# A change to a kernel

A Trainium2 kernel in raw Bass. Each change is traced through the code before it is run; then its result is given, and at the end why.

## The inputs

From the reference program:

~~~python
D_MODEL = 1024
BATCH = 1
SEQ = 128
DEPTH = 2
DEC_BATCH = 1
DEC_SEQ = 256
PAST_LEN = 128
GRID_W = 64
EPS = 1e-6
CONV_CH = 512
CONV_WIDTH = 31
N_Q_HEADS = 8
N_KV_HEADS = 2
Q_PER_KV = N_Q_HEADS // N_KV_HEADS
HEAD_DIM = 128
Q_BLOCK = 128
ROPE_THETA = 10000.0
ATTN_WIDTH = N_Q_HEADS * HEAD_DIM
KV_WIDTH = N_KV_HEADS * HEAD_DIM
IN0_WIDTH = 2 * CONV_CH + ATTN_WIDTH + 2 * KV_WIDTH
OUT0_WIDTH = CONV_CH + ATTN_WIDTH
SPLIT0 = [CONV_CH, 2 * CONV_CH, 2 * CONV_CH + ATTN_WIDTH, 2 * CONV_CH + ATTN_WIDTH + KV_WIDTH]
RET_HEADS = 8
RET_DK = 128
RET_DV = 256
RET_CHUNK = 128
RET_QK_WIDTH = RET_HEADS * RET_DK
RET_V_WIDTH = RET_HEADS * RET_DV
IN1_WIDTH = 2 * RET_QK_WIDTH + 3 * RET_V_WIDTH
SPLIT1 = [RET_QK_WIDTH, 2 * RET_QK_WIDTH, 2 * RET_QK_WIDTH + RET_V_WIDTH, 2 * RET_QK_WIDTH + 2 * RET_V_WIDTH]
N_GROUPS = 4
EXPERTS_PER_GROUP = 4
N_EXPERTS = N_GROUPS * EXPERTS_PER_GROUP
EXPERT_FF = 512
TOP_K = 2
~~~

The reference program's inputs, by name, type and shape:

~~~text
x_prompt: float32 [1, 128, 1024]
x_sample: float32 [1, 256, 1024]
cache_k0: float32 [1, 2, 128, 128]
cache_v0: float32 [1, 2, 128, 128]
state_ret_fwd1: float32 [1, 8, 128, 256]
state_ret_bwd1: float32 [1, 8, 128, 256]
c: float32 [1, 1024]
c_ctx: float32 [1024]
norm_mix_g0: float32 [1024]
mod_w0: float32 [1024, 6144]
mod_b0: float32 [6144]
in_w0: float32 [1024, 2560]
conv_w0: float32 [31, 512]
conv_b0: float32 [512]
conv_norm_g0: float32 [512]
conv_norm_b0: float32 [512]
q_norm_g0: float32 [128]
k_norm_g0: float32 [128]
out_w0: float32 [1536, 1024]
norm_ffn_g0: float32 [1024]
moe_grp_w0: float32 [1024, 4]
moe_grp_b0: float32 [4]
moe_rtr_w0: float32 [4, 1024, 4]
moe_rtr_b0: float32 [4, 4]
moe_w_gate0: float32 [16, 1024, 512]
moe_w_up0: float32 [16, 1024, 512]
moe_w_down0: float32 [16, 512, 1024]
norm_mix_g1: float32 [1024]
mod_w1: float32 [1024, 6144]
mod_b1: float32 [6144]
in_w1: float32 [1024, 8192]
ret_decay_fwd1: float32 [8]
ret_decay_bwd1: float32 [8]
out_w1: float32 [2048, 1024]
norm_ffn_g1: float32 [1024]
moe_grp_w1: float32 [1024, 4]
moe_grp_b1: float32 [4]
moe_rtr_w1: float32 [4, 1024, 4]
moe_rtr_b1: float32 [4, 4]
moe_w_gate1: float32 [16, 1024, 512]
moe_w_up1: float32 [16, 1024, 512]
moe_w_down1: float32 [16, 512, 1024]
final_norm_g: float32 [1024]
~~~

## The kernel

This version passes the check below. Parts that the changes do not touch are left out, as marked.

~~~python
from contextlib import ExitStack
import numpy as np
import concourse.bass as bass
from concourse import mybir
F32 = mybir.dt.float32
I32 = mybir.dt.int32
U32 = mybir.dt.uint32
ALU = mybir.AluOpType
ACT = mybir.ActivationFunctionType
AX = mybir.AxisListType.X
P = 128
D = 1024
KD = D // P
TT = 3
NT = TT * P
# ... lines 16 to 34 left out
PAIRS = NE // 2
FF = 512
CAP = 64
OVC = CAP // 2
OVS = (NT - CAP) // OVC
OVG = 5
MORE = 10
DIRECT = PAIRS - 2
BY_ROWS = (4, 5)
UROWS = 2 * OVC
YROWS = (DIRECT + MORE) * P
# ... lines 46 to 88 left out
    for n in range(3 * TAPS):
        for b in range(3):
            if n == PRE_TAPS * b:
                left[b] = 0
        b = min((b for b in left if left[b] < TAPS), key=lambda b: (b == prior, left[b], b))
        order.append((b, left[b]))
        left[b] += 1
        prior = b
    return order
TAP_ORDER = plan_taps()
STREAM, PLACE = [], []
MOE_SLOTS = ((2, 3, 6, 7, 4, 0, 5, 1), (4, 6, 2, 0, 5, 7, 3, 1))
APART = NSLOT
LANDING = 6 * DIRECT - 2
TERMS, SUMS = 1, 2
HALF = 256
def moe_slots(order):
    n = len(order)
    return [order[(c if c < LANDING + n else c + 1) % n] for c in range(6 * PAIRS - 1)]
def put_moe(layer):
    places = dict(zip(range(1, 6 * PAIRS), moe_slots(MOE_SLOTS[layer])))
    places[0] = APART
    for c in [*range(1, NSLOT + 1), 0, *range(NSLOT + 1, 6 * PAIRS)]:
        STREAM.append(("moe", layer, c))
        PLACE.append(places[c])
def plan_stream():
    def put(kind, layer, chunks, slots):
        for i, c in enumerate(chunks):
            STREAM.append((kind, layer, c))
            PLACE.append(slots[i % len(slots)])
    use = [("mod", 0, c) for c in range(MODS)] + [("in", 0, 0), ("in", 0, 1)]
    for n in range(3 * TT):
        use += [("in", 0, 2 + n // TT)] + MODS_BEHIND[n]
    use += MODS_ATTENTION + [("out", 0, c) for c in (1, 2, 0)]
    first = sorted(set(use), key=use.index)
    done = {key: max(n for n, k in enumerate(use) if k == key) for key in first}
    held = [None] * 5
    for key in first:
        i = min(range(5), key=lambda i: -1 if held[i] is None else done[held[i]])
        held[i] = key
        put(key[0], key[1], [key[2]], [i])
    put_moe(0)
    seen = []
    for kind, step, _ in RET:
        key = ("in", 1, step) if kind == "job" else ("out", 1, step) if kind == "out" else None
        if key and key not in seen:
            seen.append(key)
    for n, (kind, layer, c) in enumerate(seen):
        put(kind, layer, [c], [TERMS if n == len(seen) - 1 else (3, 0)[n % 2]])
    put_moe(1)
plan_stream()
INDEX = {key: i for i, key in enumerate(STREAM)}
USES = [sum(PLACE[j] == PLACE[i] for j in range(i)) for i in range(len(STREAM))]
BEFORE = [max([j for j in range(i) if PLACE[j] == PLACE[i]], default=None) for i in range(len(STREAM))]
JOBS = {}
for _c, _k in ((0, CB), (1, CB), (2, TT), (3, TT), (4, TT)):
    for _t in range(_k):
        JOBS[(0, _c, _t)] = len(JOBS) + 1
for _kind, _s, _t in RET:
    if _kind == "job":
        JOBS[(1, _s, _t)] = len(JOBS) + 1
JOBS0 = 2 * CB + 3 * TT
MOD_COLS = (5, 0)
FIRST_MOD, FIRST_COLS = 6, 0
def mod_bank(g):
    return 6 + g % 2 if g < 4 else 1 + g % 2
FIRST_BANKS = ((1, 2, 3), (7, 4, 5))
GLU_BANK = ((6, 1, 2, 3), (0, 4, 5, 7))
# ... lines 157 to 163 stand in the diff
def turn_bank(s, t, half):
    if s in NORM_BANKS:
        return NORM_BANKS[s][t] + half
    if s == 0:
        return FIRST_BANKS[half][t]
    return SECOND_BANKS[t][half]
def sel_count(l, p):
    return sum(BY_ROWS[:l]) + p + 1
def rows_count(l, p):
    return sum(PAIRS - n for n in BY_ROWS[:l]) + p - BY_ROWS[l] + 1
def rows_buffer(l, p):
    return (p - BY_ROWS[l]) % 2
def rows_landed(l, p):
    pairs = [(m, q) for m in range(l + 1) for q in range(BY_ROWS[m], PAIRS) if m < l or q <= p]
    return 16 * sum(rows_buffer(*pair) == rows_buffer(l, p) for pair in pairs)
def unit_counts(l, p):
    n, d = OVS * (PAIRS * l + p), OVS * (2 * l + max(p - DIRECT, 0))
    return [n * STEPS[0][i] + d * (STEPS[1][i] - STEPS[0][i]) for i in range(3)] + [n - d, (OVS + 1) * (PAIRS * l + p)]
PLAIN = ("q0",)
STEPS1 = [st for kind, st, t in RET if kind == "job" and t == 0 and st not in PLAIN]
PAIR_NO = {st: n for n, st in enumerate(STEPS1)}
def bank_uses(ev):
    kind, st, t = ev
    if kind == "job" and st in PAIR_NO and t:
        return [("prod", st, 0), ("prod", st, 1)] if t == 1 else [("prod", st, 2)]
    return [ev] if kind in ("job", "out") else []
JOB_EVENTS = [e for e in RET if e[0] == "job"]
OUT_EVENTS = [e for e in RET if e[0] == "out"]
SHARED = [use for e in RET for use in bank_uses(e)]
ROPES = [e for e in JOB_EVENTS if e[1][0] in "qk" and e[2] > 0]
UNTIL = {e: n for n, e in enumerate(SHARED)}
COPIED = [e for e in JOB_EVENTS if e[2] == 0 or e[1] in PLAIN or (e[1][0] in "fb" and e[2] == 2)]
COPY_NO = {e: n + 1 for n, e in enumerate(COPIED)}
OUT_NO = {e: n + 1 for n, e in enumerate(OUT_EVENTS)}
ROPE_NO = {e: n + 1 for n, e in enumerate(ROPES)}
ROPED = {e: sum(r in RET[:RET.index(e)] for r in ROPES) for e in OUT_EVENTS}
LAST_JOB = JOBS[(1,) + JOB_EVENTS[-1][1:]]
def backbone_kernel(nc, x_in, cst, par, fgain, cache_k, cache_v, st_in, mod_w, in_w, out_w, w_gate,
                    w_up, w_down, y_out, new_k, new_v, st_out):
    with ExitStack() as ctx:
        def sb(name, shape, dt=F32):
            return ctx.enter_context(nc.sbuf_tensor(name, shape, dt))[:]
        def sem(name):
            return ctx.enter_context(nc.semaphore(name))
        PS = ctx.enter_context(nc.psum_tensor("PS", [P, 8, 512], F32))
        ring = sb("ring", [P, NRING * SLOT])
        x = sb("x", [P, TT, D])
        hT = sb("hT", [P, KD, NT])
        gate_row = sb("gate_row", [P, 2, D])
        C = sb("C", [P, C_ALL])
        V = sb("V", [P, V_ALL])
        cond = sb("cond", [P, KD, 32])
        modc = sb("modc", [P, 2, 48, 2])
        gain = sb("gain", [P, 4, KD, 2])
        stat = sb("stat", [P, 64])
        counts = sb("counts", [P, PAIRS], I32)
        idx = sb("idx", [P, PAIRS], U32)
        idx2 = sb("idx2", [P, 2, TT], U32)
        brow = sb("brow", [P, PAIRS], I32)
        AREA = LOW + 2 * SLOT
        area = sb("area", [P, AREA])
        ident, ones = C[:, C_ID:C_ID + P], C[:, C_ONE:C_ONE + P]
        eps = C[:, C_EPS:C_EPS + 1]
        iota_cap = C[:, C_IOTA:C_IOTA + CAP]
        def slot(i):
            if i < NRING:
                return ring[:, i * SLOT:(i + 1) * SLOT]
            o = LOW + (i - NRING) * SLOT
# ... lines 232 to 245 left out
        yd = nc.dram_tensor("yd", [YROWS + OVS * UROWS, D], F32).ap()
# ... lines 247 to 261 left out
        over = y_ov[:, 0:TT * NE * OVS].rearrange("p (a b) -> p a b", b=OVS)
        more = y_ov[:, 512:512 + PAIRS * OVS].rearrange("p (a b) -> p a b", b=OVS)
# ... lines 264 to 311 left out
        sumsq, rms, xn_ready, xnT_mm, hT_dve, hT_act, x_ready = map(sem, (
            "sumsq", "rms", "xn_ready", "xnT_mm", "hT_dve", "hT_act", "x_ready"))
# ... lines 314 to 324 left out
        sel_ready, idx_mm, idx_ready, h_stored, gath_mm, gath_copied, egate_mm, eup_mm, silu_done, hid_ready = map(sem, (
            "sel_ready", "idx_mm", "idx_ready", "h_stored", "gath_mm", "gath_copied", "egate_mm", "eup_mm", "silu_done",
            "hid_ready"))
# ... lines 328 to 342 left out
        ov_pe, ov_act, ov_dve, ov_key, ov_stored = map(sem, ("ov_pe", "ov_act", "ov_dve", "ov_key", "ov_stored"))
        ov_picks = sem("ov_picks")
# ... lines 345 to 357 left out
        def need(eng, s, value):
            if not isinstance(value, int) or value > 0:
                eng.wait_ge(s, value)
# ... lines 361 to 385 left out
        def _(sp):
# ... lines 387 to 417 left out
            for i, (kind, l, c) in enumerate(STREAM):
# ... lines 419 to 436 left out
                else:
                    if c == 0:
                        sp.wait_ge(x_ready, TT * (2 * l + 1))
                        for half, dst in enumerate((gate_row, G)):
# ... lines 441 to 454 left out
        def _(pe):
# ... lines 456 to 481 left out
            def modulation(l, chunks):
                for c in chunks:
# ... lines 484 to 486 left out
                    if part == 0:
                        need(pe, mod_copied, g if g > 1 else 0)
# ... lines 489 to 579 left out
            for n in range(3 * TT):
# ... lines 581 to 584 left out
                need(pe, qkT_copied, n - 2)
                heads = range(4 * c, 4 * c + 4) if c < 2 else range(QH, HQK)
                for i, hd in enumerate(heads):
# ... lines 588 to 595 left out
            for u in range(TT * QH + 3):
                if u < TT * QH:
                    t, hd = u // QH, u % QH
                    need(pe, exp_done, u - 1)
# ... lines 600 to 605 left out
                if 2 <= u < TT * QH + 2:
                    w = u - 2
                    pe.wait_ge(pr_ready, w + 1)
                    need(pe, prT_copied, w - 1)
# ... lines 610 to 612 left out
                if u >= 3:
# ... lines 614 to 616 left out
                    if w % 4 == 0:
                        need(pe, o_copied, w // 4)
                    tiles = [0] if t == 0 else [1, 2, 3]
                    for i, kt in enumerate(tiles):
# ... lines 621 to 666 left out
            def experts(l):
# ... lines 668 to 730 left out
                    for i in range(4):
                        mm = pe.transpose(PS[:, 4, i * P:(i + 1) * P], hid[:, i * P:(i + 1) * P], ident)
                    return mm
                def down(p):
                    W = [[], []]
                    for part in range(2):
                        w = here(6 * p + 4 + part)
                        for half in range(2):
                            for k in range(2):
                                for e in range(2):
                                    mm = pe.matmul(PS[64 * e:64 * e + 64, 5 + half, :], hidT[:, 2 * part + k, 64 * e:64 * e + 64],
                                                   w[e][k][:, half * 512:half * 512 + 512],
                                                   start=part == 0 and k == 0, stop=part == 1 and k == 1)
                            if part == 1:
                                mm.then_inc(down_mm, 1)
                        if part == 0:
                            mm.then_inc(down_half, 1)
                        W = [W[e] + w[e] for e in range(2)]
                    return W
                def gather(half, pick):
                    for i in range(4):
                        k = 4 * half + i
                        for t in range(TT):
                            mm = pe.matmul(PS[:, 2 + half, i * P:(i + 1) * P], h[:, t, k * P:(k + 1) * P],
                                           pick[:, t, :], start=t == 0, stop=t == TT - 1)
                    return mm
                def turn_picks(pick):
                    for t in range(TT):
                        mm = pe.transpose(PS[:, 7, t * P:(t + 1) * P], pick[:, t, :], ident)
                    return mm
                def scatter(p, n):
                    t, half = BACK[n]
                    return pe.matmul(PS[:, BACK_BANK[p - DIRECT][n], :], selT[:, t, :],
                                     ygate[cnd(t)][:, half * 512:half * 512 + 512], start=True, stop=True)
                def up_few(j, W):
                    for k in range(KD):
                        for half in range(2):
                            for e in range(2):
                                o = 64 * half + OVC * e
                                mm = pe.matmul(PS[o:o + OVC, j, 0:HALF], gT_few[:, k, OVC * e:OVC * e + OVC],
                                               W[e][k][:, half * HALF:half * HALF + HALF], start=k == 0, stop=k == KD - 1)
                    return mm
                def down_few(W):
                    for k in range(4):
                        for half in range(2):
                            for e in range(2):
                                o = 64 * half + OVC * e
                                mm = pe.matmul(PS[o:o + OVC, 5, :], hidT[:, k % 2, 64 * (k // 2) + OVC * e:64 * (k // 2) + OVC * e + OVC],
                                               W[e][k][:, half * 512:half * 512 + 512], start=k == 0, stop=k == 3)
                    return mm
                def unit(p, a, b, c, e, W):
                    pe.wait_ge(ov_picks, e + 1)
                    for k in range(KD):
                        for t in range(TT):
                            mm = pe.matmul(PS[:, 2, k * UROWS:(k + 1) * UROWS], h[:, t, k * P:(k + 1) * P],
                                           sel_ov[:, t, 0:UROWS], start=t == 0, stop=t == TT - 1)
                    mm.then_inc(ov_pe, 1)
                    pe.wait_ge(ov_act, b + 1)
                    if p >= DIRECT:
                        pe.wait_ge(x_added, 6 * (2 * l + p - DIRECT) + 6)
                    up_few(0, W[0:2]).then_inc(ov_pe, 1)
                    up_few(1, W[2:4]).then_inc(ov_pe, 1)
                    if p >= DIRECT:
                        pe.wait_ge(ov_dve, c + 1)
                        turn_picks(sel_ov).then_inc(ov_pe, 1)
                    pe.wait_ge(ov_dve, c + (1 if p < DIRECT else 2))
                    for i in range(2):
                        mm = pe.transpose(PS[:, 4, i * P:(i + 1) * P], hid[:, i * P:(i + 1) * P], ident)
                    mm.then_inc(ov_pe, 1)
# ... lines 800 to 814 stand in the diff
                    da, db, dc = STEPS[direct]
                    d = 2 * l + p - DIRECT
                    if p == 2:
                        pe.wait_ge(gate_copied, 4 * s + 4)
                    mm, W = up(0, p, gate_half)
                    mm.then_inc(egate_mm, 1)
                    mm, w = up(1, p, up_half)
                    mm.then_inc(eup_mm, 1)
                    W += w
                    next_tokens(p, 0)
                    if direct:
                        need(pe, x_added, 6 * d)
                        need(pe, ov_dve, c)
                        pe.wait_ge(selw_ready, d + 1)
                        turn_picks(sel).then_inc(selT_mm, 1)
                    if p == 0:
                        pe.wait_ge(counts_ready, l + 1)
                    n = pe.value_load(counts[0:1, p:p + 1], min_val=0, max_val=NT)
                    pe.wait_ge(hid_ready, g + 1)
                    hid_turn().then_inc(hidT_mm, 1)
                    next_tokens(p, 1)
                    if BY_ROWS[l] <= p + 3 < PAIRS:
                        token_rows(p + 3)
                    if p == 1:
                        gate_rows(s, (0, 1, 2, 3), [0])
                        pe.wait_ge(gath_copied, 2 * g + 4)
                        gate_rows(s, (0, 1, 2, 3), [1])
                    pe.wait_ge(hidT_copied, g + 1)
                    need(pe, y_copied, 2 * (DIRECT * l + min(p, DIRECT)))
                    need(pe, ov_act, b)
                    W += down(p)
                    if direct:
                        pe.wait_ge(selT_copied, d + 1)
                        if p == DIRECT:
                            pe.wait_ge(gath_copied, 2 * g + 4)
                        for n6 in range(2 * TT):
                            if n6 < 3 or n6 == 4:
                                pe.wait_ge(y_gated, 4 * d + (1, 2, 3, 0, 4)[n6])
                            scatter(p, n6).then_inc(scat_mm, 1)
                    with pe.If(n < CAP + 1):
                        need(pe, ov_pe, a)
                        pe.sem_inc(ov_pe, da * OVS)
                    with pe.Else():
                        if p + 1 < PAIRS:
                            pe.wait_ge(gath_copied, 2 * g + 4)
                        if direct:
                            pe.wait_ge(x_added, 6 * d + 2)
                        else:
                            pe.wait_ge(y_copied, 2 * (DIRECT * l + p) + 2)
                        with pe.Fori(0, OVS // OVG) as v:
                            with pe.If(n > v * (OVG * OVC) + CAP):
                                with pe.Fori(0, OVG) as u:
                                    with pe.If(n > v * (OVG * OVC) + u * OVC + CAP):
                                        unit(p, v * (OVG * da) + u * da + a, v * (OVG * db) + u * db + b,
                                             v * (OVG * dc) + u * dc + c, v * OVG + u + e, W)
                                    with pe.Else():
                                        pe.wait_ge(ov_pe, v * (OVG * da) + u * da + a)
                                        pe.sem_inc(ov_pe, da)
                                    pe.nop()
                            with pe.Else():
                                pe.wait_ge(ov_pe, v * (OVG * da) + a)
                                pe.sem_inc(ov_pe, OVG * da)
                            pe.nop()
                    pe.nop()
                pe.wait_ge(sel_ready, sel_count(l, 0))
                gather(0, sel).then_inc(gath_mm, 1)
                pe.wait_ge(counts_ready, l + 1)
                gather(1, sel).then_inc(gath_mm, 1)
                for p in range(PAIRS):
# ... lines 884 to 908 left out
            for ev in RET:
# ... lines 910 to 934 left out
                elif kind == "job":
                    i = INDEX[("in", 1, a)]
                    arrived(pe, i)
                    if a == "q0":
                        if b == 1:
                            turn_tile(2, 2)
                        elif b == 0:
                            pe.wait_ge(x_ready, 2 * TT)
# ... lines 943 to 956 left out
                elif kind == "turn":
# ... lines 958 to 961 left out
                    for t in range(TT):
                        for j, src in enumerate((qtok, ktok)):
                            need(pe, turn_copied, 6 * a + 2 * t + j - 1 if t else 0)
# ... lines 965 to 967 left out
                elif kind == "A":
# ... lines 969 to 971 left out
                    need(pe, yr_ready, TT * a)
# ... lines 973 to 979 left out
                    for i, t in enumerate((0, 0, 1, 2)):
# ... lines 981 to 984 left out
                elif kind == "B":
# ... lines 986 to 988 left out
                    need(pe, mixT_copied, 2 * sum(e[0] == "C" for e in RET[:RET.index(ev)]))
# ... lines 990 to 1014 left out
        def _(act):
# ... lines 1016 to 1027 left out
            def norm_stats(s, t):
# ... lines 1029 to 1032 left out
                else:
                    act.wait_ge(x_ready, TT * (s - 1) + t + 1)
# ... lines 1035 to 1037 left out
            def last_stats(s):
# ... lines 1039 to 1043 left out
                act.wait_ge(x_ready, TT * s)
# ... lines 1045 to 1083 left out
            act.sem_inc(ov_stored, 16)
# ... lines 1085 to 1099 left out
            for n in range(3 * TT):
# ... lines 1101 to 1116 left out
                for i, hd in enumerate(heads):
# ... lines 1118 to 1142 left out
            for u in range(TT * QH + 3):
                if u < TT * QH:
                    n = P if u < QH else 3 * P
                    act.wait_ge(s_max, u + 1)
                    need(act, prT_mm, u - 2)
# ... lines 1148 to 1172 left out
            def experts(l):
# ... lines 1174 to 1186 left out
                def copy2(dst, bank):
                    for half in range(2):
                        a = act.activation(dst[:, half * 512:half * 512 + 512], PS[:, bank + half, :], ACT.Copy)
# ... lines 1190 to 1196 left out
                def unit(p, a, b, at, stored, n, bound):
                    act.wait_ge(ov_pe, a + 1)
                    act.activation(gT_few.rearrange("p a b -> p (a b)"), PS[:, 2, :], ACT.Copy).then_inc(ov_act, 1)
                    act.wait_ge(ov_pe, a + 2)
                    act.activation(sgate[:, 0:HALF], PS[:, 0, 0:HALF], ACT.Silu).then_inc(ov_act, 1)
                    with act.If(n < bound):
                        act.sem_inc(expert_free[0], 2)
                        act.wait_ge(ov_pe, a + 3)
                        act.sem_inc(expert_free[1], 2)
                    act.wait_ge(ov_pe, a + 4)
                    if p >= DIRECT:
                        act.activation(selT.rearrange("p a b -> p (a b)"), PS[:, 7, 0:NT], ACT.Copy)
                        act.wait_ge(ov_pe, a + 5)
                    act.activation(hidT[:, 0:2, :].rearrange("p a b -> p (a b)"), PS[:, 4, 0:HALF], ACT.Copy).then_inc(ov_act, 1)
                    if p < DIRECT:
                        act.wait_ge(ov_pe, a + 5)
# ... lines 1213 to 1218 left out
                    else:
                        act.wait_ge(ov_pe, a + 6)
                        act.sem_inc(ov_act, 1)
# ... lines 1222 to 1224 left out
                def pair(p):
                    g, direct = base + p, p >= DIRECT
                    a, b, c, o, _ = unit_counts(l, p)
                    da, db, dc = STEPS[direct]
                    d = 2 * l + p - DIRECT
# ... lines 1230 to 1233 left out
                    with act.If(n < CAP + 1):
                        act.wait_ge(gate_half, g + 1)
                        act.sem_inc(expert_free[0], 1)
                        act.wait_ge(egate_mm, g + 1)
                        act.sem_inc(expert_free[0], 1)
                        act.activation(sgate, PS[:, 0, :], ACT.Silu).then_inc(silu_done, 1)
                        act.wait_ge(up_half, g + 1)
                        act.sem_inc(expert_free[1], 1)
                        act.wait_ge(eup_mm, g + 1)
                        act.sem_inc(expert_free[1], 1)
# ... lines 1244 to 1248 left out
                    if direct:
# ... lines 1250 to 1260 left out
                    if direct:
                        act.wait_ge(down_mm, 2 * g + 2)
                    else:
                        need(act, pair_stored, 16 * (DIRECT * l + p))
# ... lines 1265 to 1268 left out
                        act.wait_ge(y_copied, 2 * (DIRECT * l + p) + 2)
# ... lines 1270 to 1274 left out
                    with act.If(n > CAP):
                        unit(p, a, b, at + P, 32 * o + 16, n, CAP + OVC + 1)
                        with act.If(n < CAP + OVC + 1):
                            act.wait_ge(ov_act, b + db)
                            act.sem_inc(ov_act, db * (OVS - 1))
                            if not direct:
                                act.wait_ge(ov_stored, 32 * o + 48)
                                act.sem_inc(ov_stored, 32 * (OVS - 1))
                        with act.Else():
                            with act.Fori(1, OVS) as u:
                                with act.If(n > u * OVC + CAP):
                                    unit(p, u * da + a, u * db + b, at + u * UROWS + P, u * 32 + 32 * o + 16, n,
                                         u * OVC + CAP + OVC + 1)
                                with act.Else():
                                    act.wait_ge(ov_act, u * db + b)
                                    act.sem_inc(ov_act, db)
                                    if not direct:
                                        act.wait_ge(ov_stored, u * 32 + 32 * o + 16)
                                        act.sem_inc(ov_stored, 32)
                                act.nop()
                        act.sem_inc(expert_free[2], 2)
                    with act.Else():
                        need(act, ov_act, b)
                        act.sem_inc(ov_act, db * OVS)
                        if not direct:
                            act.wait_ge(ov_stored, 32 * o + 16)
                            act.sem_inc(ov_stored, 32 * OVS)
# ... lines 1302 to 1312 left out
            def copy_products(a):
                n, part = PAIR_NO[a], int(a[1])
                if a[0] == "q":
                    need(act, mix_ready, 4 * part)
                elif a[0] == "k":
                    need(act, kd_ready, 4 * part)
                elif a[0] == "v":
                    need(act, rB_mm, TT * 2 * (part - 1))
                else:
                    need(act, mix_ready, 2 * (part - 1))
                act.wait_ge(prod_mm, 2 * n + 1)
                need(act, sums_done, 6 * n - 4)
# ... lines 1325 to 1344 left out
            for ev in RET:
# ... lines 1346 to 1352 left out
                elif kind == "job" and ev in COPY_NO:
                    act.wait_ge(proj_mm, JOBS[(1, a, b)])
                    bank, part = UNTIL[ev] % 3, int(a[1])
                    if a == "f1" and b == 0:
                        act.wait_ge(gate_mm, 12)
                    if a[0] == "q":
                        need(act, mix_ready, 4 * part)
# ... lines 1360 to 1362 left out
                    if a[0] in "fb":
                        dst = sg1[part % 2][:, "fb".index(a[0]), :, :]
                        need(act, mix_ready, 2 * (part - 1))
                    if a[0] == "v":
                        need(act, rB_mm, TT * 2 * (part - 1))
                    if a[0] == "k":
                        need(act, kd_ready, 4 * part)
                    act.activation(dst[:, b, :], PS[:, bank, :],
# ... lines 1371 to 1373 left out
                elif kind == "turn":
                    for t in range(TT):
                        for j, dst in enumerate((q1T, k1T)):
# ... lines 1377 to 1379 left out
                elif kind == "A":
                    act.wait_ge(rA_mm, 3 * a + 2)
                    need(act, state_out, 32 * a)
# ... lines 1383 to 1398 left out
                elif kind == "C":
                    o = 2 * (a % 2)
                    if a % 2 == 0:
                        need(act, out_mm, 6 + 6 * (a // 2) if a else 0)
# ... lines 1403 to 1419 left out
        def _(pool):
# ... lines 1421 to 1427 left out
            for j in range(1, TAPS):
                need(pool, pool_chain, 2 * (j - 2) + 1 if j > 2 else 0)
# ... lines 1430 to 1434 left out
            def experts(l):
# ... lines 1436 to 1449 left out
                pool.wait_ge(pair_stored, 16 * DIRECT * (l + 1))
                pool.wait_ge(ov_stored, 32 * OVS * DIRECT * (l + 1) + 16)
                pool.wait_ge(expert_free[2], 2 * (base + DIRECT))
# ... lines 1453 to 1458 left out
            for i in range(MORE):
                pool.dma_start(yd[(DIRECT + i) * P:(DIRECT + i + 1) * P, :], C[:, 0:D]).then_inc(yd_filled, 16)
# ... lines 1461 to 1467 left out
            for a in range(RH):
# ... lines 1469 to 1471 left out
                need(pool, rA_mm, 3 * a)
                for i, (t, d) in enumerate(((0, 0), (0, 1), (1, 0), (2, 1))):
# ... lines 1474 to 1479 left out
        def _(dve):
# ... lines 1481 to 1576 left out
            last = [None] * 3
            def conv_tap(b, j):
# ... lines 1579 to 1582 left out
                else:
                    dve.wait_ge(dve_chain, last[b])
# ... lines 1585 to 1588 left out
                else:
                    last[b] = mark(i)
# ... lines 1591 to 1616 left out
            for n in range(3 * TT):
# ... lines 1618 to 1627 left out
                need(dve, qk_ready, n - 1)
# ... lines 1629 to 1665 left out
            for i in range(6):
# ... lines 1667 to 1673 left out
                if half:
                    i.then_inc(x_ready, 1)
# ... lines 1676 to 1681 left out
            def experts(l):
# ... lines 1683 to 1722 left out
                def weighted(p, pick):
                    o = 2 * (p - DIRECT)
                    pick = pick.rearrange("p t (e c) -> p t e c", e=2)
                    return dve.tensor_tensor(pick, pick, wl[:, :, o:o + 2].unsqueeze(3).to_broadcast([P, TT, 2, CAP]), ALU.mult)
                def weighted_few(p):
                    o = 2 * (p - DIRECT)
                    few = [sel_ov[:, :, 64 * i:64 * i + UROWS].rearrange("p t (e c) -> p t e c", e=2) for i in range(2)]
                    for i in (1, 0):
                        j = dve.tensor_tensor(few[i], few[0], wl[:, :, o:o + 2].unsqueeze(3).to_broadcast([P, TT, 2, OVC]),
                                              ALU.mult)
                    return j
                def more_picks(p, count, step):
                    keys = key[:, :, 2 * p:2 * p + 2]
                    dve.tensor_scalar(keys, keys, -float(step), None, ALU.add).then_inc(ov_key, 1)
                    dve.wait_ge(ov_key, count)
                    dve.tensor_tensor(sel_ov[:, :, 0:UROWS].rearrange("p t (e c) -> p t e c", e=2),
                                      keys.unsqueeze(3).to_broadcast([P, TT, 2, OVC]),
                                      iota_cap[:, 0:OVC].unsqueeze(1).unsqueeze(1).to_broadcast([P, TT, 2, OVC]),
                                      ALU.is_equal).then_inc(ov_picks, 1)
# ... lines 1742 to 1748 left out
                for i, hot in enumerate((o1, o2)):
# ... lines 1750 to 1753 left out
                steps = C[:, C_STEP:C_STEP + OVS]
                key48 = key.rearrange("p a b -> p (a b)")
                link(dve.tensor_tensor(more, cntf.unsqueeze(2).to_broadcast([P, PAIRS, OVS]),
                                       steps.unsqueeze(1).to_broadcast([P, PAIRS, OVS]), ALU.is_gt))
# ... lines 1758 to 1765 left out
                link(dve.tensor_tensor(over, key48.unsqueeze(2).to_broadcast([P, TT * NE, OVS]),
                                       steps.unsqueeze(1).to_broadcast([P, TT * NE, OVS]), ALU.is_gt))
                land = C[:, C_LAND:C_LAND + 2 * OVS].rearrange("p (e u) -> p e u", e=2)
                over2 = over.rearrange("p (a e) u -> p a e u", e=2)
                link(dve.tensor_tensor(over2, over2, land.unsqueeze(1).to_broadcast([P, TT * PAIRS, 2, OVS]), ALU.mult))
# ... lines 1771 to 1778 left out
                kept = 2 * DIRECT
# ... lines 1780 to 1784 left out
                    link(dve.tensor_tensor(wl2 if c else wl, em[:, :, kept:NE],
                                           rs[:, 8 + c, :].unsqueeze(2).to_broadcast([P, TT, 4]), ALU.mult))
                    link(dve.tensor_tensor(em, em, ke, ALU.mult))
                    link(dve.tensor_reduce(row[:, c, :], em[:, :, 0:kept], AX, ALU.add))
                link(dve.tensor_tensor(wl, wl, wl2, ALU.add))
                dve.tensor_copy(idx2, row).then_inc(rows_ready, 1)
                def back_to_x(t):
                    dve.wait_ge(y1_scaled, TT * l + t + 1)
                    dve.wait_ge(y2_back[t], 16 * (l + 1))
                    link(dve.scalar_tensor_tensor(y1[l][t], y2[l][t], there[:, 1, t:t + 1], y1[l][t], ALU.mult, ALU.add))
                    link(dve.tensor_tensor(y1[l][t], y1[l][t], gate_row[:, cnd(t), :], ALU.mult))
                    dve.tensor_tensor(x[:, t, :], x[:, t, :], y1[l][t], ALU.add).then_inc(combined, 1)
                    dve.wait_ge(combined, TT * l + t + 1)
                def gated():
                    for half in range(2):
                        for c in range(2):
                            yield half, c, dve.tensor_tensor(ygate[c][:, half * 512:half * 512 + 512], PS[:, 5 + half, :],
                                                             gate_row[:, c, half * 512:half * 512 + 512], ALU.mult)
                def add(p, n):
                    t, half = BACK[n]
                    c = slice(half * 512, half * 512 + 512)
                    return dve.tensor_tensor(x[:, t, c], x[:, t, c], PS[:, BACK_BANK[p - DIRECT][n], :], ALU.add)
                def pair(p):
                    g, direct, last = base + p, p >= DIRECT, p == PAIRS - 1
                    a, b, c, _, e = unit_counts(l, p)
                    d = 2 * l + p - DIRECT
                    da, db, dc = STEPS[direct]
                    n = dve.value_load(counts[0:1, p:p + 1], min_val=0, max_val=NT)
                    if BY_ROWS[l] <= p + 3 < PAIRS:
                        picks(p + 3, sel_ov).then_inc(early_ready, 1)
                    if p + 1 <= DIRECT:
                        dve.wait_ge(gath_mm, 2 * g + 2)
                        if p + 1 < BY_ROWS[l]:
                            picks(p + 1, sel).then_inc(sel_ready, 1)
                        elif p + 1 == DIRECT:
                            link(picks(p + 1, sel))
                            weighted(p + 1, sel).then_inc(selw_ready, 1)
                    elif last:
                        dve.wait_ge(selT_mm, d)
                        link(picks(p, sel))
                        weighted(p, sel).then_inc(selw_ready, 1)
                        for t in range(2):
                            back_to_x(t)
                    if p == 1:
                        dve.wait_ge(expert_free[0], 2 * base + 1)
                        gate_diag(s)
                    dve.wait_ge(silu_done, g + 1)
                    dve.wait_ge(eup_mm, g + 1)
                    dve.tensor_tensor(hid, sgate, PS[:, 1, :], ALU.mult).then_inc(hid_ready, 1)
                    if last:
                        back_to_x(2)
                    if BY_ROWS[l] <= p + 3 < PAIRS:
                        token_rows(p + 3)
                    if p == DIRECT:
                        dve.wait_ge(gate_copied, 4 * s + 4)
                        dve.wait_ge(pair_stored, 16 * DIRECT * (l + 1))
                        dve.wait_ge(ov_stored, 32 * OVS * DIRECT * (l + 1) + 16)
                    if direct:
                        dve.wait_ge(down_mm, 2 * g + 1)
                        for half, k, i in gated():
                            i.then_inc(y_gated, 1)
                            if half == 0 and k == 1:
                                dve.wait_ge(down_mm, 2 * g + 2)
                    def unit(a, b, c):
                        if direct:
                            dve.wait_ge(ov_pe, a + 1)
                            weighted_few(p).then_inc(ov_dve, 1)
                        dve.wait_ge(ov_act, b + 2)
                        dve.wait_ge(ov_pe, a + 3)
# ... lines 1854 to 1871 stand in the diff
                        if direct:
                            for n6 in range(2 * TT):
                                dve.wait_ge(scat_mm, 6 * d + n6 + 1)
# ... lines 1875 to 1891 stand in the diff
                                    dve.sem_inc(ov_dve, dc)
                                    dve.wait_ge(ov_picks, u + e + 1)
# ... lines 1894 to 1907 stand in the diff
                                add(p, n6).then_inc(x_added, 1)
# ... lines 1909 to 1920 stand in the diff
                for p in range(PAIRS):
                    pair(p)
            experts(0)
            norm(2)
            dve.wait_ge(hT_dve, 2 * TT + 4)
            dve.wait_ge(hT_act, 2 * TT + 4)
            a11, a12 = hT[:, 0:4, cols(1)], hT[:, 4:8, cols(1)]
            a21, a22 = hT[:, 0:4, cols(2)], hT[:, 4:8, cols(2)]
            dve.tensor_tensor(hsum[:, 0], a21, a22, ALU.add).then_inc(hsum_ready, 1)
            dve.tensor_tensor(hsum[:, 1], a11, a21, ALU.subtract).then_inc(hsum_ready, 1)
            dve.wait_ge(hsum_ready, 1)
            dve.tensor_tensor(hsum[:, 2], hsum[:, 0], a11, ALU.subtract).then_inc(hsum_ready, 1)
            dve.wait_ge(hsum_ready, 3)
            dve.tensor_tensor(hsum[:, 3], a12, hsum[:, 2], ALU.subtract).then_inc(hsum_ready, 1)
            gate_diag(2)
            dve.wait_ge(dec_ready, 1)
            dve.tensor_scalar(dec[:, 4, :], dec[:, 4, :], -1.0, None, ALU.mult).then_inc(dec_ready, 1)
            dve.wait_ge(dec_ready, 3)
            def roped(ev):
                _, a, b = ev
                src = (qtok if a[0] == "q" else ktok)[:, b, :].rearrange("p (a b) -> p a b", a=4)
                need(dve, rope_done, ROPE_NO[ev] - 1)
                rope(rtmp[:, 0, :].rearrange("p (a b) -> p a b", a=4), rtmp[:, 1, :].rearrange("p (a b) -> p a b", a=4),
                     src, 4, C[:, C_COS + P * (b - 1):C_COS + P * b],
                     C[:, C_SIN + P * (b - 1):C_SIN + P * b]).then_inc(rope_done, 1)
            def pair_sums(a, b):
                m = PAIR_NO[a]
                if b == 0:
                    i = INDEX[("in", 1, a)]
                    w = wslot(i)
                    arrived(dve, i)
                    if m:
                        dve.wait_ge(proj_mm, JOBS[(1, STEPS1[m - 1], 2)])
                    low, high = w[:, 0:4, :], w[:, 4:8, :]
                    for j, (u, v) in enumerate(((low[:, :, HALF:], low[:, :, 0:HALF]), (high[:, :, HALF:], low[:, :, HALF:]),
                                                (high[:, :, HALF:], term[:, 0]), (high[:, :, 0:HALF], term[:, 2]))):
                        if j > 1:
                            dve.wait_ge(term_ready, 4 * m + (1, 3)[j - 2])
                        dve.tensor_tensor(term[:, j], u, v, ALU.subtract).then_inc(term_ready, 1)
                    return
                dst = target(a)
                middle, last = dst[:, 512 + HALF:1024 + HALF], dst[:, 1024 + HALF:1536]
                if b == 1:
                    dve.wait_ge(prod_copied, 2 * m + 1)
                    dve.tensor_tensor(dst[:, 512:512 + HALF], products[:, 0:HALF], products[:, HALF:],
                                      ALU.add).then_inc(sums_done, 1)
                    return
                second, third = (PS[:, UNTIL[("prod", a, i)] % 3, :] for i in (1, 2))
                dve.wait_ge(prod_copied, 2 * m + 2)
                dve.tensor_tensor(last, last, products[:, 0:HALF], ALU.add).then_inc(sums_done, 1)
                dve.wait_ge(prod_mm, 2 * m + 2)
                dve.wait_ge(sums_done, 6 * m + 2)
                dve.tensor_tensor(middle.rearrange("p (a b) -> p a b", a=2), last.unsqueeze(1).to_broadcast([P, 2, HALF]),
                                  second.rearrange("p (a b) -> p a b", a=2), ALU.add).then_inc(sums_done, 1)
                dve.wait_ge(proj_mm, JOBS[(1, a, 2)])
                dve.wait_ge(sums_done, 6 * m + 3)
                dve.tensor_tensor(last, last, third[:, 0:HALF], ALU.add).then_inc(sums_done, 1)
                dve.tensor_tensor(middle, middle, third, ALU.add).then_inc(sums_done, 1)
                dve.wait_ge(sums_done, 6 * m + 4)
                dve.tensor_tensor(last, last, third[:, HALF:], ALU.add).then_inc(sums_done, 1)
            ahead = {0: ("job", "f1", 1), 1: ("job", "b1", 2), 2: ("job", "v2", 1), 3: ("job", "b2", 1), 4: ("A", 5, 0),
                     5: ("A", 6, 0), 6: ("out", 2, 0)}
            order = list(RET)
            for a, ev in ahead.items():
                order.remove(("C", a, 0))
                order.insert(order.index(ev), ("C", a, 0))
            for ev in order:
                kind, a, b = ev
# ... lines 1989 to 1997 left out
                elif kind == "out":
# ... lines 1999 to 2003 left out
                    need(dve, rope_done, ROPED[ev])
# ... lines 2005 to 2008 left out
                    if a == 3 and half:
                        i.then_inc(x_ready, 1)
                        dve.wait_ge(x_ready, 6 + t + 1)
# ... lines 2012 to 2020 left out
                elif kind == "A":
                    dve.wait_ge(rA_mm, 3 * a + 1)
                    dve.wait_ge(mask_ready, a + 1)
                    need(dve, yr_sq, a)
# ... lines 2025 to 2034 left out
                elif kind == "B":
                    need(dve, mix_ready, a)
# ... lines 2037 to 2049 left out
                elif kind == "C":
                    dve.wait_ge(yr_rms, a + 1)
                    link(dve.reciprocal(stat[:, 30:36], stat[:, 24:30]))
                    need(dve, mixT_mm, 2 * a)
# ... lines 2054 to 2064 left out
def shape_constants():
# ... lines 2066 to 2102 left out
    c[:, C_STEP:C_STEP + OVS] = CAP + np.arange(OVS) * OVC
    c[:, C_LAND:C_LAND + 2 * OVS] = OVC
# ... lines 2105 to 2132 left out
        return nc.dram_tensor(name, shape, _mybir.dt.from_np(_np.dtype("float32")), kind="ExternalOutput").ap()
# ... lines 2134 to 2161 left out
~~~

## The check

Each version is built for the chip and then run in the instruction-level simulator with its race detector on. The run must end, and the outputs must be finite and agree with the reference within bounds. A version can fail by a data race, a semaphore race, a deadlock, NaN or inf, wrong values, a read of memory that it has not written, or a refusal by the build. The simulator fills memory that was never written with NaN and refuses most reads of bytes that still belong to an earlier tile.

## Change 1, to the kernel above

~~~diff
--- before.py
+++ after.py
@@ -157,7 +157,7 @@
 SECOND_BANKS = ((5, 6), (3, 4), (7, 5))
 BACK = ((0, 0), (1, 0), (0, 1), (2, 0), (1, 1), (2, 1))
 BACK_BANK = ((2, 3, 4, 7, 5, 6), (2, 3, 4, 7, 0, 1))
-FEW_BACK = ((1, 2), (2, 6), (0, 4))
+FEW_BACK = (((0, 6), (1, 2), (2, 4)), ((0, 6), (1, 2), (2, 0)))
 STEPS = ((5, 4, 1), (9, 4, 5))
 NORM_BANKS = {1: (6, 0, 2), 3: (6, 4, 2)}
 BACK_TO_H = {1: (4, 6, 0), 3: (0, 4, 6)}
@@ -800,15 +800,13 @@
                     pe.wait_ge(ov_act, b + 3)
                     down_few(W[4:6]).then_inc(ov_pe, 1)
                     if p >= DIRECT:
-                        for t, bank in FEW_BACK:
-                            pe.wait_ge(ov_dve, c + (3 if t else 4))
+                        for t, bank in FEW_BACK[p - DIRECT]:
+                            pe.wait_ge(ov_dve, c + (4 if t else 3))
                             for half in range(2):
                                 q = slice(64 * half, 64 * half + UROWS)
                                 mm = pe.matmul(PS[:, bank + half, :], selT[q, t, :], ygate[cnd(t)][q, 0:512],
                                                start=True, stop=True)
-                            if t:
-                                mm.then_inc(ov_pe, 1)
-                        mm.then_inc(ov_pe, 1)
+                            mm.then_inc(ov_pe, 1)
                 def pair(p):
                     g, direct = base + p, p >= DIRECT
                     a, b, c, _, e = unit_counts(l, p)
@@ -1854,18 +1852,25 @@
                         dve.tensor_tensor(hid[:, 0:HALF], sgate[:, 0:HALF], PS[:, 1, 0:HALF], ALU.mult).then_inc(ov_dve, 1)
                         if direct:
                             dve.wait_ge(ov_pe, a + 6)
-                            for k in (1, 0):
+                            for k in (0, 1):
                                 for half in range(2):
                                     q = slice(64 * half, 64 * half + UROWS)
                                     i = dve.tensor_tensor(ygate[k][q, 0:512], PS[q, 5, :],
                                                           gate_row[q, k, half * 512:half * 512 + 512], ALU.mult)
                                 i.then_inc(ov_dve, 1)
-                            for n3, (t, bank) in enumerate(FEW_BACK):
-                                dve.wait_ge(ov_pe, a + 7 + n3)
-                                i = dve.tensor_tensor(x[:, t, :], x[:, t, :],
-                                                      PS[:, bank:bank + 2, :].rearrange("p a b -> p (a b)"), ALU.add)
+                    def few_back(a, c, done):
+                        for n3, (t, bank) in enumerate(FEW_BACK[p - DIRECT]):
+                            dve.wait_ge(ov_pe, a + 7 + n3)
+                            i = dve.tensor_tensor(x[:, t, :], x[:, t, :],
+                                                  PS[:, bank:bank + 2, :].rearrange("p a b -> p (a b)"), ALU.add)
+                            if done:
+                                i.then_inc(x_ready, 1)
+                        if done:
+                            dve.wait_ge(x_ready, TT * (2 * l + 2))
+                            dve.sem_inc(ov_dve, 1)
+                        else:
                             i.then_inc(ov_dve, 1)
-                            dve.wait_ge(ov_dve, c + 5)
+                        dve.wait_ge(ov_dve, c + 5)
                     with dve.If(n > CAP):
                         need(dve, ov_pe, a)
                         more_picks(p, e + 1, CAP)
@@ -1875,17 +1880,24 @@
                                 add(p, n6).then_inc(x_added, 1)
                             dve.wait_ge(x_added, 6 * d + 6)
                         unit(a, b, c)
-                        more_picks(p, e + 2, OVC)
                         with dve.If(n < CAP + OVC + 1):
-                            dve.wait_ge(ov_dve, c + dc)
+                            if direct:
+                                few_back(a, c, last)
+                            else:
+                                dve.wait_ge(ov_dve, c + dc)
                             dve.sem_inc(ov_dve, dc * (OVS - 1))
-                            dve.wait_ge(ov_picks, e + 2)
-                            dve.sem_inc(ov_picks, OVS - 1)
-                            dve.sem_inc(ov_key, OVS - 1)
+                            dve.wait_ge(ov_picks, e + 1)
+                            dve.sem_inc(ov_picks, OVS)
+                            dve.sem_inc(ov_key, OVS)
                         with dve.Else():
+                            if direct:
+                                few_back(a, c, False)
+                            more_picks(p, e + 2, OVC)
                             with dve.Fori(1, OVS) as u:
                                 with dve.If(n > u * OVC + CAP):
                                     unit(u * da + a, u * db + b, u * dc + c)
+                                    if direct:
+                                        few_back(u * da + a, u * dc + c, False)
                                     more_picks(p, u + e + 2, OVC)
                                 with dve.Else():
                                     dve.wait_ge(ov_dve, u * dc + c)
@@ -1894,14 +1906,20 @@
                                     dve.sem_inc(ov_picks, 1)
                                     dve.sem_inc(ov_key, 1)
                                 dve.nop()
+                            if last:
+                                dve.sem_inc(x_ready, TT)
                         dve.nop()
-                        if last:
-                            dve.sem_inc(x_ready, TT)
                     with dve.Else():
                         dve.wait_ge(down_half, g + 1)
                         dve.sem_inc(expert_free[2], 1)
                         dve.wait_ge(down_mm, 2 * g + 2)
                         dve.sem_inc(expert_free[2], 1)
+                        need(dve, ov_dve, c)
+                        dve.sem_inc(ov_dve, dc * OVS)
+                        need(dve, ov_picks, e)
+                        dve.sem_inc(ov_picks, OVS + 1)
+                        need(dve, ov_key, e)
+                        dve.sem_inc(ov_key, OVS + 1)
                         if direct:
                             for n6 in range(2 * TT):
                                 dve.wait_ge(scat_mm, 6 * d + n6 + 1)
@@ -1909,12 +1927,6 @@
                                 if last and BACK[n6][1]:
                                     dve.wait_ge(x_added, 6 * d + n6 + 1)
                                     dve.sem_inc(x_ready, 1)
-                        need(dve, ov_dve, c)
-                        dve.sem_inc(ov_dve, dc * OVS)
-                        need(dve, ov_picks, e)
-                        dve.sem_inc(ov_picks, OVS + 1)
-                        need(dve, ov_key, e)
-                        dve.sem_inc(ov_key, OVS + 1)
                     if direct and not last:
                         dve.wait_ge(x_added, 6 * d + 6)
                     dve.nop()
~~~

### Trace

1. The hunks in order.
 - `FEW_BACK` becomes one triple list per direct pair: `(0,6),(1,2),(2,4)` and `(0,6),(1,2),(2,0)`.
 - PE `unit` indexes it by `p - DIRECT`, swaps the thresholds to `c + (4 if t else 3)` and increments `ov_pe` after every tile.
 - DVE `unit` writes `ygate` in order k = 0, 1. The three adds into `x` move to `few_back(a, c, done)`, which may increment `x_ready`.
 - After the first unit, the single-unit branch drops the second `more_picks` and adds OVS to `ov_picks` and `ov_key`. The other branch calls `few_back` and then `more_picks`.
 - The loop gains `few_back`. `x_ready += TT` moves into the multi-unit branch.
 - In the n <= CAP branch the `ov_dve`, `ov_picks` and `ov_key` increments move ahead of the adds.

2. `ov_pe` per direct unit must total `STEPS[1][0]` = 9. The increments are gather 1, `up_few` 2 and 3, `turn_picks` 4, hid transposes 5, `down_few` 6, then one for each of three tiles: 7, 8, 9. The old code gave t=1 and t=2 one inside the loop and t=0 one after it, also three. `few_back` waits on `a + 7 + n3`, so 7, 8, 9 match tiles 0, 1, 2 on both sides, as both iterate the same list.

3. `ov_dve` must total 5. `weighted_few` gives c+1, the hid product c+2, `ygate[0]` c+3, `ygate[1]` c+4, and `few_back` c+5. PE reads `ygate[cnd(t)]`. The definition of `cnd` is left out, but the old thresholds (3 for t nonzero with k=1 first, 4 for t=0) imply cnd(0)=0 and 1 otherwise. In the new order t=0 waits c+3 (`ygate[0]`) and t=1, 2 wait c+4 (`ygate[1]`). The threshold swap agrees with the loop swap.

4. Do the new scatter banks collide with live readers? First direct pair, t=0, banks 6 and 7, after c+3.
 - Bank 7 held the turned picks. ACT copies it to `selT` before its `hidT` copy, and PE has passed `ov_act >= b + 3`; ScalarE is strict FIFO.
 - Bank 6 was last read by the adds of `BACK_BANK`, covered by `x_added ... + 6`.
 - DVE may still read bank 5 for `ygate[1]` at that moment. That is a different bank, so the bank-collision rule of the Trainium skill's PSUM page is not touched.

5. Banks 2 and 3 for t=1: the last reader of bank 2 is ACT's `gT_few` copy, at b+1. Bank 3 belongs to the pair's adds, done by `x_added`. For t=2 of the first pair, banks 4 and 5: ACT read bank 4 for `hidT` at b+3, and DVE's two reads of bank 5 end at c+4, which that tile waits for. Had t=2 kept a threshold of 3 this would collide; `4 if t` prevents it.

6. Last pair, t=2, banks 0 and 1. Bank 0 is read by ACT's Silu at b+2, below the b+3 that PE waited for. Bank 1 is read by the DVE hid product at c+2, which PE waits for in `c + (1 if p < DIRECT else 2)`. Both banks are free.

7. Can PE run ahead while DVE still reads in `few_back`? After the first direct pair, PE's next pair begins with `up(0)` and `up(1)`, whose outputs are read from banks 0 and 1; list 0 does not use those. Before `turn_picks(sel)` into bank 7 comes `need(pe, ov_dve, c)` with the next pair's c, which is the old c + 5·OVS. That value is reached only after `few_back`'s c+5 wait and the later increments. Banks 2 to 7 are therefore protected.

8. Second unit, u=1: PE starts at `ov_picks >= e + 2`. That increment now comes from a `more_picks` issued after `few_back(a, c, False)`, which ends in `dve.wait_ge(ov_dve, c + 5)`. So bank 2 is not regathered, nor banks 0 and 1 refilled, until the adds have read them. A middle trip u=2 has the same form: `few_back(u * da + a, u * dc + c, False)`, then picks e+4, needed by u=3. On the last trip an extra pick goes unused, as before. Trips not taken wait on `u * dc + c`, the sum so far.

9. Counts for picks. Single-unit: the first `more_picks` leaves `ov_picks` and `ov_key` at e+1, and adding OVS gives e+OVS+1. Multi-unit: e+1, then e+2, then OVS-1 trips of one each give e+OVS+1. n <= CAP adds OVS+1 directly. All equal `unit_counts`' (OVS+1) per pair. Does anyone consume the dropped pick? PE enters u=1 only if n > OVC + CAP, false there. `key` columns 2p:2p+2 belong to this pair, so the missing subtraction reaches no other pair.

10. `sel_ov` reuse with the pick gone: the next writer on DVE is `picks(p + 3, sel_ov)` or the next `more_picks`. PE's gather read is finished, since DVE waited for `a + 3`, and for direct pairs `turn_picks` at a+4 is below a+6. DVE's own earlier `more_picks` write is covered by `dve.wait_ge(ov_picks, e + 1)`, and for direct pairs the later `weighted_few` writes by `dve.wait_ge(ov_dve, c + 5)` in `few_back`.

11. `x_ready` values: layer 0's mixer leaves 3 and its experts must leave 6; retention gives 9 (`6 + t + 1`), the second experts 12. In the done path the three adds raise it to 4, 5, 6 in tile order 0, 1, 2, and `norm_stats` for s=2 waits `3 + t + 1`. The reorder to 0, 1, 2 makes each count mean its own tile; with the old order 1, 2, 0 a count of 4 would have released an unfinished tile 0. `TT * (2 * l + 2)` is 6 and 12. The multi-unit path adds TT once, after waits on every unit. n <= CAP adds three at n6 = 2, 4, 5, also tiles 0, 1, 2. No path adds twice.

12. Early release: may the norm after layer 0 start while `few_back` is still reading banks? `SECOND_BANKS` gives tile 0 banks 5 and 6, with 2, 3, 0, 1 still to read; tile 1 gets 3 and 4, with only 0 and 1 left; tile 2 comes after all. Even the earliest possible transpose finds no shared bank. The q0 job waits `x_ready >= 2 * TT`. The norm bodies are left out, but the n <= CAP path releases tile by tile likewise.

13. Done path on `ov_dve`: `sem_inc(ov_dve, 1)` comes after the `x_ready` wait, and tile 2's add needed a+9, which needed c+4. So the sequencer increment cannot overtake the `ygate` increments. The following `wait_ge(c + 5)` and `dc * (OVS - 1)` complete c + 5·OVS.

14. Moved increments in the n <= CAP branch: `ov_dve` may reach its end before the `scat_mm` adds. PE's next direct pair has its own `need(pe, x_added, 6 * d)`, which covers all six adds. DVE's waits there are for values DVE itself has already produced, so no cycle arises.

15. Operands: the instructions are the old ones with other bank starts, each `bank:bank+2` within 0 to 7. The adds read one PSUM and one SBUF input, which is legal for VectorE. `few_back` reads `p`, `l`, `last` and `d`-free names from `pair`, all defined.

16. Weighing: no fault was found. The riskiest access is the scatter of tile 2 into banks 4 and 5 after bank 5's readers, closed by `c + (4 if t else 3)`. Next is the tile-wise `x_ready`, closed by the tile order. What remains is unseen norm code reacting to the earlier release. The forecast is that the version passes.

Verdict before the run: it passes the check (chance of passing: 86 in 100).

### Result

The version passed the check.

## Why change 1 passed

A near version failed with a data race:

~~~text
PsumBankConflict: PSUM bank conflict (core 0): PE WRITE(PS) and the earlier DVE READ(PS) both use PSUM bank 0, partitions 0-31, and nothing orders them: the earlier instruction is DVE instruction #426 and engine PE is only synchronized with DVE instructions through #423.
Prior Instruction I-12423 : DVE TensorTensor wait:S[ov_pe]>=309 out=[dt.float32@x_set+2048:[[3072, 128], [1, 1024]]] in=[dt.float32@x_set+2048:[[3072, 128], [1, 1024]], dt.float32@PS_set:[[4096, 128], [1, 1024]]] op=AluOpType.add  update:S[ov_dve]++1
[cut]
~~~

From that version to this one:

~~~diff
--- before.py
+++ after.py
@@ -158,5 +158,5 @@
 BACK = ((0, 0), (1, 0), (0, 1), (2, 0), (1, 1), (2, 1))
 BACK_BANK = ((2, 3, 4, 7, 5, 6), (2, 3, 4, 7, 0, 1))
-FEW_BACK = ((0, 6), (1, 2), (2, 0))
+FEW_BACK = (((0, 6), (1, 2), (2, 4)), ((0, 6), (1, 2), (2, 0)))
 STEPS = ((5, 4, 1), (9, 4, 5))
 NORM_BANKS = {1: (6, 0, 2), 3: (6, 4, 2)}
@@ -801,5 +801,5 @@
                     down_few(W[4:6]).then_inc(ov_pe, 1)
                     if p >= DIRECT:
-                        for t, bank in FEW_BACK:
+                        for t, bank in FEW_BACK[p - DIRECT]:
                             pe.wait_ge(ov_dve, c + (4 if t else 3))
                             for half in range(2):
@@ -1860,5 +1860,5 @@
                                 i.then_inc(ov_dve, 1)
                     def few_back(a, c, done):
-                        for n3, (t, bank) in enumerate(FEW_BACK):
+                        for n3, (t, bank) in enumerate(FEW_BACK[p - DIRECT]):
                             dve.wait_ge(ov_pe, a + 7 + n3)
                             i = dve.tensor_tensor(x[:, t, :], x[:, t, :],
~~~

The place most likely to break is the boundary between the two direct pairs. The next pair's `up(0, p, gate_half)` and `up(1, p, up_half)` write banks 0 and 1 before PE reaches `need(pe, ov_dve, c)`, so no printed wait there covers the previous pair's overflow adds.

The near version used `((0, 6), (1, 2), (2, 0))` for both pairs, so tile 2's add read banks 0 and 1. The message shows that add: output at `x_set+2048` (2 × 1024), input at the start of `PS_set`, 1024 wide, and `S[ov_dve]++1`. PE was synchronized only through #423, while the add is #426. The PE write is cut from the message; it is likely the next pair's `up(0, ...)`.

This version's `FEW_BACK[0]` puts tile 2 in `(2, 4)`, banks 4 and 5, which the next pair's printed code rewrites only after that `need`. `FEW_BACK[1]` keeps `(2, 0)`: no direct pair follows in that layer, and `SECOND_BANKS` gives tiles 0 and 1 banks 5, 6, 3 and 4.

The deciding rule is the PSUM page's: TensorE and VectorE must not be in one bank and quadrant at once. The simulator's message applies it.

On a chip. No chip run of this version is shown, and a pass in the simulator leaves that open.

The trace in hindsight. The forecast was right. Step 7 decided it: PE's next pair starts in banks 0 and 1, and "list 0 does not use those". That is the hazard the near version ran into.

Step 15 is false in "`few_back` reads `p`, `l`, `last`": its body reads `p` and `l`, and takes `done`; one caller passes `last` and the other two pass `False`.

Step 5 is false in "Had t=2 kept a threshold of 3 this would collide": an earlier tile in PE's program order has already waited for `c + 4` (tile 1 in this version, tile 0 under the old expression), so tile 2's matmuls would still follow the last read of bank 5. Step 5 also counts two DVE reads of bank 5 where the loop issues four, two for each `k`.

Step 16 ranks the bank 4 and 5 scatter first, although the near run broke at step 7's place.

Step 3 inferred `cnd`. Step 12 rested on left-out norm bodies, and step 7 on the unseen body of `next_tokens`. The pass settles these for the simulator's runs only.

To carry over. When a change moves results to other PSUM banks, check for each pair or trip which banks the other engine writes first afterwards, and whether a wait on the reader's completion precedes that write. One bank list can be safe for the last trip and unsafe for an earlier one.
